# Sample-state update of the retention heads: stacked float32r products replaced by row-tiled fp32 products

A Trainium2 kernel in Tile, reviewed for correctness before it was run.

## The reference

~~~python
import math
import jax, jax.numpy as jnp
from jax import lax
import numpy as np
D_MODEL = 2048
BATCH = 1
SEQ = 256
DEPTH = 1
DEC_BATCH = 8
DEC_SEQ = 8
PAST_LEN = 2048
PAGE_SIZE = 128
MIX_WIDTH = D_MODEL
RET_WIDTH = MIX_WIDTH // 2
CONV_WIDTH = MIX_WIDTH - RET_WIDTH
RET_HEADS = 8
RET_DIM = RET_WIDTH // RET_HEADS
RET_CHUNK = 128
CONV_K = 3
ROPE_BASE = 10000.0
N_MEM = 256
XA_HEADS = 4
XA_DIM = D_MODEL // XA_HEADS
D_FF = -(-8 * D_MODEL // (3 * 256)) * 256
IN_COLS = 4 * RET_WIDTH + 3 * CONV_WIDTH
RMS_EPS = 1e-6
GN_EPS = 1e-5
kernel_name = "hybrid_retention_shortconv_memxattn_step"
def rmsnorm(x, g):
    xf = x.astype(jnp.float32)
    y = xf * lax.rsqrt(jnp.mean(xf * xf, axis=-1, keepdims=True) + RMS_EPS)
    return (y * g.astype(jnp.float32)).astype(x.dtype)
def rotary(x, pos):
    half = x.shape[-1] // 2
    inv = ROPE_BASE ** (-jnp.arange(half, dtype=jnp.float32) / half)
    ang = pos.astype(jnp.float32)[:, None] * inv[None, :]
    cos = jnp.cos(ang)[None, :, None, :]
    sin = jnp.sin(ang)[None, :, None, :]
    x1, x2 = x[..., :half], x[..., half:]
    return jnp.concatenate([x1 * cos - x2 * sin, x1 * sin + x2 * cos], axis=-1)
def retention(q, k, v, s0):
    B, T, H, D = q.shape
    L = RET_CHUNK if T % RET_CHUNK == 0 else T
    n = T // L
    lg = jnp.log(1.0 - 2.0 ** (-5.0 - jnp.arange(H, dtype=jnp.float32)))
    idx = jnp.arange(L, dtype=jnp.float32)
    rel = idx[:, None] - idx[None, :]
    dmask = jnp.exp(jnp.where(rel[None] >= 0, rel[None] * lg[:, None, None], -jnp.inf))
    q_dec = jnp.exp((idx + 1.0)[:, None] * lg[None, :])
    k_dec = jnp.exp((L - 1.0 - idx)[:, None] * lg[None, :])
    chunk_dec = jnp.exp(L * lg)
    def to_chunks(t):
        return jnp.moveaxis(t.reshape(B, n, L, H, D), 1, 0)
    def step(s, inp):
        qc, kc, vc = inp
        scores = jnp.einsum('blhd,bmhd->bhlm', qc, kc) * dmask[None]
        inner = jnp.einsum('bhlm,bmhd->blhd', scores, vc)
        cross = jnp.einsum('blhd,bhde->blhe', qc, s) * q_dec[None, :, :, None]
        s_new = s * chunk_dec[None, :, None, None] + jnp.einsum(
            'blhd,blhe->bhde', kc * k_dec[None, :, :, None], vc)
        return s_new, inner + cross
    s_fin, out = lax.scan(step, s0, (to_chunks(q), to_chunks(k), to_chunks(v)))
    out = jnp.moveaxis(out, 0, 1).reshape(B, T, H, D)
    return out, s_fin
def mixer_sublayer(x, pos, s0, conv_buf, ln_g, w_in, conv_w, gn_g, w_out):
    B, T, _ = x.shape
    h = rmsnorm(x, ln_g)
    z = h @ w_in
    R, C = RET_WIDTH, CONV_WIDTH
    q, k, v, g, bg, cg, hin = jnp.split(
        z, [R, 2 * R, 3 * R, 4 * R, 4 * R + C, 4 * R + 2 * C], axis=-1)
    q = rotary(q.astype(jnp.float32).reshape(B, T, RET_HEADS, RET_DIM), pos)
    k = rotary(k.astype(jnp.float32).reshape(B, T, RET_HEADS, RET_DIM), pos) * (RET_DIM ** -0.5)
    v = v.astype(jnp.float32).reshape(B, T, RET_HEADS, RET_DIM)
    o, s_new = retention(q, k, v, s0.astype(jnp.float32))
    mu = jnp.mean(o, axis=-1, keepdims=True)
    var = jnp.mean(jnp.square(o - mu), axis=-1, keepdims=True)
    on = ((o - mu) * lax.rsqrt(var + GN_EPS)).reshape(B, T, R) * gn_g.astype(jnp.float32)
    ret_out = (jax.nn.silu(g.astype(jnp.float32)) * on).astype(x.dtype)
    u = cg * hin
    u_pad = jnp.concatenate([conv_buf.astype(u.dtype), u], axis=1)
    conv = (conv_w[0] * u_pad[:, :T] + conv_w[1] * u_pad[:, 1:T + 1]
            + conv_w[2] * u_pad[:, 2:T + 2])
    conv_out = bg * conv
    new_buf = u_pad[:, -(CONV_K - 1):]
    mix = jnp.concatenate([ret_out, conv_out], axis=-1) @ w_out
    return x + mix, s_new, new_buf
def memory_kv(mem, ln_mem_g, w_mk, w_mv):
    B, N, _ = mem.shape
    hm = rmsnorm(mem, ln_mem_g)
    mk = (hm @ w_mk).reshape(B, N, XA_HEADS, XA_DIM)
    mv = (hm @ w_mv).reshape(B, N, XA_HEADS, XA_DIM)
    return mk, mv
def memory_xattn_sublayer(x, ln_g, w_xq, w_xo, mk, mv):
    B, T, _ = x.shape
    h = rmsnorm(x, ln_g)
    q = (h @ w_xq).reshape(B, T, XA_HEADS, XA_DIM).astype(jnp.float32)
    s = jnp.einsum('bthd,bnhd->bhtn', q, mk.astype(jnp.float32)) * (XA_DIM ** -0.5)
    p = jax.nn.softmax(s, axis=-1)
    o = jnp.einsum('bhtn,bnhd->bthd', p, mv.astype(jnp.float32)).reshape(B, T, D_MODEL)
    return x + o.astype(x.dtype) @ w_xo
def ffn_sublayer(x, ln_g, w_gate, w_up, w_down):
    h = rmsnorm(x, ln_g)
    return x + (jax.nn.silu(h @ w_gate) * (h @ w_up)) @ w_down
def setup_inputs(seed: int = 0) -> dict:
    key = jax.random.key(seed)
    ks = jax.random.split(key, 24)
    f32 = jnp.float32
    def nrm(k, shape, scale=1.0):
        return jax.random.normal(k, shape, f32) * scale
    def gain(k, shape):
        return 1.0 + 0.05 * jax.random.normal(k, shape, f32)
    return {
        "x_prompt": nrm(ks[0], (BATCH, SEQ, D_MODEL)),
        "x_sample": nrm(ks[1], (DEC_BATCH, DEC_SEQ, D_MODEL)),
        "mem_prompt": nrm(ks[2], (BATCH, N_MEM, D_MODEL)),
        "state_ret": nrm(ks[3], (DEPTH, DEC_BATCH, RET_HEADS, RET_DIM, RET_DIM)),
        "state_conv": nrm(ks[4], (DEPTH, DEC_BATCH, CONV_K - 1, CONV_WIDTH)),
        "cache_mem_k": nrm(ks[5], (DEPTH, DEC_BATCH, N_MEM, XA_HEADS, XA_DIM)),
        "cache_mem_v": nrm(ks[6], (DEPTH, DEC_BATCH, N_MEM, XA_HEADS, XA_DIM)),
        "ln_mix_g": gain(ks[7], (DEPTH, D_MODEL)),
        "w_in": nrm(ks[8], (DEPTH, D_MODEL, IN_COLS), D_MODEL ** -0.5),
        "conv_w": nrm(ks[9], (DEPTH, CONV_K, CONV_WIDTH), CONV_K ** -0.5),
        "ret_gn_g": gain(ks[10], (DEPTH, RET_WIDTH)),
        "w_mix_out": nrm(ks[11], (DEPTH, MIX_WIDTH, D_MODEL), MIX_WIDTH ** -0.5),
        "ln_mem_g": gain(ks[12], (DEPTH, D_MODEL)),
        "ln_xa_g": gain(ks[13], (DEPTH, D_MODEL)),
        "w_xq": nrm(ks[14], (DEPTH, D_MODEL, D_MODEL), D_MODEL ** -0.5),
        "w_mk": nrm(ks[15], (DEPTH, D_MODEL, D_MODEL), D_MODEL ** -0.5),
        "w_mv": nrm(ks[16], (DEPTH, D_MODEL, D_MODEL), D_MODEL ** -0.5),
        "w_xo": nrm(ks[17], (DEPTH, D_MODEL, D_MODEL), D_MODEL ** -0.5),
        "ln_ffn_g": gain(ks[18], (DEPTH, D_MODEL)),
        "w_gate": nrm(ks[19], (DEPTH, D_MODEL, D_FF), D_MODEL ** -0.5),
        "w_up": nrm(ks[20], (DEPTH, D_MODEL, D_FF), D_MODEL ** -0.5),
        "w_down": nrm(ks[21], (DEPTH, D_FF, D_MODEL), D_FF ** -0.5),
        "final_g": gain(ks[22], (D_MODEL,)),
    }
def reference(x_prompt, x_sample, mem_prompt, state_ret, state_conv, cache_mem_k, cache_mem_v,
              ln_mix_g, w_in, conv_w, ret_gn_g, w_mix_out, ln_mem_g, ln_xa_g, w_xq, w_mk, w_mv,
              w_xo, ln_ffn_g, w_gate, w_up, w_down, final_g):
    Bp, Tp, _ = x_prompt.shape
    Bs, Ts, _ = x_sample.shape
    pos_p = jnp.arange(Tp, dtype=jnp.int32)
    pos_s = PAST_LEN + jnp.arange(Ts, dtype=jnp.int32)
    yp, ys = x_prompt, x_sample
    ret_p, ret_s, conv_p, conv_s, mk_p_all, mv_p_all = [], [], [], [], [], []
    for l in range(DEPTH):
        s0_p = jnp.zeros((Bp, RET_HEADS, RET_DIM, RET_DIM), jnp.float32)
        buf0_p = jnp.zeros((Bp, CONV_K - 1, CONV_WIDTH), x_prompt.dtype)
        yp, sp, cp = mixer_sublayer(yp, pos_p, s0_p, buf0_p, ln_mix_g[l], w_in[l], conv_w[l],
                                    ret_gn_g[l], w_mix_out[l])
        ys, ss, cs = mixer_sublayer(ys, pos_s, state_ret[l], state_conv[l], ln_mix_g[l], w_in[l],
                                    conv_w[l], ret_gn_g[l], w_mix_out[l])
        mk_p, mv_p = memory_kv(mem_prompt, ln_mem_g[l], w_mk[l], w_mv[l])
        yp = memory_xattn_sublayer(yp, ln_xa_g[l], w_xq[l], w_xo[l], mk_p, mv_p)
        ys = memory_xattn_sublayer(ys, ln_xa_g[l], w_xq[l], w_xo[l], cache_mem_k[l], cache_mem_v[l])
        yp = ffn_sublayer(yp, ln_ffn_g[l], w_gate[l], w_up[l], w_down[l])
        ys = ffn_sublayer(ys, ln_ffn_g[l], w_gate[l], w_up[l], w_down[l])
        ret_p.append(sp)
        ret_s.append(ss)
        conv_p.append(cp)
        conv_s.append(cs)
        mk_p_all.append(mk_p)
        mv_p_all.append(mv_p)
    y_prompt = rmsnorm(yp, final_g)
    y_sample = rmsnorm(ys, final_g)
    state_ret_prompt = jnp.stack(ret_p)
    state_ret_sample = jnp.stack(ret_s)
    state_conv_prompt = jnp.stack(conv_p)
    state_conv_sample = jnp.stack(conv_s)
    cache_mem_k_prompt = jnp.stack(mk_p_all)
    cache_mem_v_prompt = jnp.stack(mv_p_all)
    return (y_prompt, y_sample, state_ret_prompt, state_ret_sample, state_conv_prompt,
            state_conv_sample, cache_mem_k_prompt, cache_mem_v_prompt)
_drawn_inputs = setup_inputs
def setup_inputs(seed=0):
    import zlib
    import numpy as np
    out = dict(_drawn_inputs(seed))
    spreads = {}
    factors = {'ret_gn_g': 3.284, 'ln_xa_g': 8.0, 'ln_ffn_g': 2.779}
    for name, (base, spread) in spreads.items():
        noise = np.random.default_rng([zlib.crc32(name.encode()), seed]).standard_normal(out[name].shape)
        drawn = base * np.exp(spread * noise) if base else spread * noise
        out[name] = __import__('jax').numpy.asarray(drawn.astype(out[name].dtype))
    for name, factor in factors.items():
        out[name] = (out[name] * factor).astype(out[name].dtype)
    return out
~~~

## The kernel before

This version passed the check below.

Parts that the change does not touch are left out, as marked.

~~~python
from collections import deque
from contextlib import ExitStack
import numpy as np
import concourse.bass as bass
import concourse.tile as tile
from concourse import mybir
from concourse.masks import make_identity
from concourse._compat import with_exitstack
F32 = mybir.dt.float32
F32R = mybir.dt.float32r
AF = mybir.ActivationFunctionType
ALU = mybir.AluOpType
AX = mybir.AxisListType
ENG = mybir.EngineType
PSUM = bass.MemoryType.PSUM
P = 128
D = 2048
KT = D // P
TP = 256
NB, TS = 8, 8
T = TP + NB * TS
NM = 256
H, HD = 8, 128
RW = H * HD
XH, XD = 4, 512
DFF = 5632
PAST = 2048
EPS = 1e-6
GEPS = 1e-5
PADDED = 3 * P
PHASES = ((0, 8), (8, 7), (15, 7))
X_COLS = (256, 256, 512, 512, 512)
RATE_RET = 0.9
US_ROW, US_KV = 0.88, 1.36
KEY_STEP, VALUE_STEP, LANDED = (0.62, 0.70), (3.0, 3.6), 11.0
LN_MIX, LN_XA, LN_FFN, LN_OUT, GN_G, CONV_W = 0, 16, 32, 48, 64, 72
N_ROWS = 96
# ... lines 38 to 40 left out
def shape_constants():
    half = HD // 2
    inv = (10000.0 ** (-np.arange(half) / half)).astype(np.float32)
    pos = np.concatenate([np.arange(TP), np.tile(PAST + np.arange(TS), NB)]).astype(np.float32)
# ... lines 45 to 47 left out
    lg = decays()
    scale = HD ** -0.5
    i = np.arange(TP)
    rel = i[None, :] - i[:, None]
# ... lines 52 to 58 left out
    for h in range(H):
        g = lg[h]
        full = np.where(rel >= 0, np.exp(np.maximum(rel, 0) * g), 0.0) * scale
        ret[h, :, 0:256] = full[0:P]
        ret[h, :, 256:384] = full[P:, P:]
        ret[h, :, 384:512] = np.where(live_s, np.exp(np.maximum(rel_s, 0) * g), 0.0) * scale
        for p in range(2):
            mine = real & (b % 2 == p)
            ret[h, :, 512 + P * p:640 + P * p] = np.where(mine, np.exp((t + 1) * g), 0.0)[None, :]
            ret[h, :, 768 + p] = np.exp((TP - 1 - P * p - row) * g) * scale
        ret[h, :, 770] = np.exp((TS - 1 - t) * g) * scale
    own = np.stack([real & (b % 2 == p) for p in range(2)]
                   + [(row % 32 // TS == n) & (row < 96) for n in range(4)]
                   + [row % 32 == q for q in range(32)], 1)
    return rot.astype(np.float32), ret.astype(np.float32), own.astype(np.float32)
class Weights:
    def __init__(self, nc, raw_pool, part_pool, plan, folded, load_ahead, split_ahead):
# ... lines 76 to 84 left out
    def load_to(self, n):
        while self.loaded < min(n, len(self.plan)):
            w, k0, kc, c0, cc = self.plan[self.loaded]
            raw = self.raw_pool.tile([P, kc, cc], F32, tag="w_raw", name=f"w_raw{self.loaded}")
# ... lines 89 to 95 left out
    def split_to(self, n):
        while self.split < min(n, len(self.subs)):
# ... lines 98 to 101 left out
            hi = self.part_pool.tile([P, kc, cc], F32R, tag="w_hi", name=f"w_hi{self.split}")
            lo = self.part_pool.tile([P, kc, cc], F32R, tag="w_lo", name=f"w_lo{self.split}")
            self.nc.scalar.copy(out=hi, in_=src)
            self.nc.vector.tensor_tensor(out=lo, in0=src, in1=hi.bitcast(F32), op=ALU.subtract)
            self.parts[self.split] = (hi, lo)
            self.split += 1
    def next(self):
# ... lines 109 to 112 left out
        hi, lo = self.parts.pop(n)
        return self.plan[c][1] + s, kc, hi, lo
@with_exitstack
def step_kernel(ctx, tc, a, o):
    nc = tc.nc
    V, S, G, PE, DMA, OUT = nc.vector, nc.scalar, nc.gpsimd, nc.tensor, nc.sync, nc.gpsimd
    lg = decays()
    ctx.enter_context(tc.manual_schedule(engines={ENG.PE, ENG.Activation, ENG.DVE}))
    const = ctx.enter_context(tc.tile_pool(name="const", bufs=1))
    state = ctx.enter_context(tc.tile_pool(name="state", bufs=1))
    wraw = ctx.enter_context(tc.tile_pool(name="wraw", bufs=4))
    wpart = ctx.enter_context(tc.tile_pool(name="wpart", bufs=5))
    small = ctx.enter_context(tc.tile_pool(name="small", bufs=2))
    psacc = ctx.enter_context(tc.tile_pool(name="psacc", bufs=4, space=PSUM))
    psmix = ctx.enter_context(tc.tile_pool(name="psmix", bufs=4, space=PSUM))
    count = [0]
    def uid(s):
        count[0] += 1
        return f"{s}_{count[0]}"
    def acc_tile():
        return psacc.tile([P, 512], F32, tag="acc", name=uid("acc"))
    def mix_tile():
        return psmix.tile([P, 512], F32, tag="mix", name=uid("mix"))
# ... lines 136 to 202 left out
    ident = const.tile([P, P], F32, name="ident")
    make_identity(nc, ident)
    ones = const.tile([P, P], F32, name="ones")
    V.memset(ones, 1.0)
    mean_col = const.tile([P, 1], F32, name="mean_col")
    V.memset(mean_col, 1.0 / D)
    neg_half = const.tile([P, 4], F32, name="neg_half")
    V.memset(neg_half, -0.5)
    gains = const.tile([P, N_ROWS], F32, name="gains")
    own = const.tile([P, 38], F32, name="own")
    const.tile([P, 72], F32, name="fill_c")
    x_res = state.tile([P, KT, T], F32, name="x_res")
    a_hi = state.tile([P, KT, T], F32R, name="a_hi")
    a_lo = state.tile([P, KT, T], F32R, name="a_lo")
    def gain(base, k):
        return gains[:, base + k:base + k + 1]
    def split_gain(hi, lo, src, g):
        S.activation(out=hi, in_=src, func=AF.Copy, scale=g)
        V.scalar_tensor_tensor(out=lo, in0=src, scalar=g, in1=hi.bitcast(F32), op0=ALU.mult,
                               op1=ALU.subtract)
    def split(hi, lo, src):
        S.copy(out=hi, in_=src)
        V.tensor_tensor(out=lo, in0=src, in1=hi.bitcast(F32), op=ALU.subtract)
    def inv_root(out, var, eps):
        n = var.shape[-1]
        v = small.tile([P, n], F32, tag="inv_root", name=uid("inv_root"))
        V.tensor_scalar(out=v, in0=var, scalar1=eps, scalar2=None, op0=ALU.add)
        G.tensor_tensor(out=out, in0=v, in1=neg_half[:, 0:n], op=ALU.pow)
    def across(dst, cols, scale=None):
        diags = []
        for j in range(3):
            n = min(P, T - P * j)
            diag = small.tile([P, P], F32, tag="diag", name=uid("diag"), bufs=3)
            V.tensor_scalar(out=diag[:n, :n], in0=ident[:n, :n], scalar1=cols[:n, j:j + 1],
                            scalar2=scale, op0=ALU.mult, op1=ALU.bypass if scale is None else ALU.mult)
            diags.append(diag)
        yield
        ps = mix_tile()
        for j, diag in enumerate(diags):
            n = min(P, T - P * j)
            PE.matmul(ps[:, P * j:P * j + n], ones[:n, :], diag[:n, :n], start=True, stop=True)
        S.copy(out=dst, in_=ps[:, 0:T])
    def token_stats(*sqs):
        tops = [P, P, T - 2 * P]
        ps = [mix_tile() for _ in tops]
        for i, sq in enumerate(sqs):
            for j, n in enumerate(tops):
                PE.matmul(ps[j][:n, 0:1], sq[:, P * j:P * j + n], mean_col, start=(i == 0),
                          stop=(i == len(sqs) - 1))
        v = small.tile([P, 3], F32, tag="tok_v", name=uid("tok_v"))
        V.memset(v[64:P, 2:3], 1.0)
        for j, n in enumerate(tops):
            V.tensor_scalar(out=v[:n, j:j + 1], in0=ps[j][:n, 0:1], scalar1=EPS, scalar2=None,
                            op0=ALU.add)
        r = small.tile([P, 3], F32, tag="tok_r", name=uid("tok_r"))
        G.tensor_tensor(out=r, in0=v, in1=neg_half[:, 0:3], op=ALU.pow)
        return r
    def add_square(sq, x, first):
        if first:
            S.activation(out=sq, in_=x, func=AF.Square)
        else:
            t = small.tile([P, T], F32, tag="sq_t", name=uid("sq_t"), bufs=1)
            S.activation(out=t, in_=x, func=AF.Square)
            G.tensor_tensor(out=sq, in0=sq, in1=t, op=ALU.add)
    r_tab = const.tile([P, T], F32, name="r_tab")
    sq_sum = const.tile([P, T], F32, name="sq_sum")
    mixer = ExitStack()
    mixc = mixer.enter_context(tc.tile_pool(name="mixc", bufs=1))
    r_sq = mixc.tile([P, T], F32, name="r_sq")
    rot_c = mixc.tile([P, T], F32, name="rot_c")
    rot_s = mixc.tile([P, T], F32, name="rot_s")
    conv0 = mixc.tile([P, 8, 2 * NB], F32, name="conv0")
    loading = ExitStack()
    ld = loading.enter_context(tc.tile_pool(name="ld", bufs=1, side="right"))
    rot = ld.tile([P, 2, T], F32, name="rot")
    conv_buf = ld.tile([2 * NB, RW], F32, name="conv_buf")
    ssq_x = ld.tile([P, 3, len(X_COLS)], F32, name="ssq_x")
    V.memset(ssq_x, 0.0)
    rows = [ld.tile([n, P], F32, name=f"rows{i}") for i, n in enumerate((KT, N_ROWS - KT))]
    DMA.dma_start(out=rows[0], in_=a["ln_mix_g"][0].rearrange("(r c) -> r c", c=P))
    for at, name in ((LN_XA, "ln_xa_g"), (LN_FFN, "ln_ffn_g"),
                     (LN_OUT, "final_g"), (GN_G, "ret_gn_g")):
        src = a[name] if name == "final_g" else a[name][0]
        n = src.shape[0] // P
        OUT.dma_start(out=rows[1][at - KT:at - KT + n, :], in_=src.rearrange("(r c) -> r c", c=P))
    OUT.dma_start(out=rows[1][CONV_W - KT:N_ROWS - KT, :],
                  in_=a["conv_w"][0].rearrange("k (r c) -> (k r) c", c=P))
    x_tok = []
    def load_x():
        c0, cc = sum(X_COLS[:len(x_tok)]), X_COLS[len(x_tok)]
        x = ld.tile([P, 3, cc], F32, name=uid("x_tok"))
# ... lines 294 to 306 left out
    DMA.dma_start(out=rot, in_=a["rot"])
    OUT.dma_start(out=own, in_=a["own"])
    DMA.dma_start(out=conv_buf, in_=a["state_conv"][0].rearrange("b k c -> (b k) c"))
    def put_gains(i):
        n0, n = (0, KT) if i == 0 else (KT, N_ROWS - KT)
        ps = mix_tile()
        PE.transpose(ps[:, 0:n], rows[i], ident[0:n, 0:n])
        V.tensor_copy(out=gains[:, n0:n0 + n], in_=ps[:, 0:n])
    def token_squares():
        for c, x in enumerate(x_tok):
            for j in range(3):
                n = min(P, T - P * j)
                junk = ld.tile([P, 512], F32, tag="junk", name=uid("junk"), bufs=2)
                S.activation(out=junk[:n, 0:X_COLS[c]], in_=x[:n, j, :], func=AF.Square,
                             accum_out=ssq_x[:n, j, c:c + 1])
                yield
    def token_tiles(k0):
# ... lines 324 to 327 left out
        for k in (k0, k0 + 1):
            at = P * k - c0
            ps = mix_tile()
            for j in range(3):
                n = min(P, T - P * j)
                PE.transpose(ps[:, P * j:P * j + n], x_tok[c][:n, j, at:at + P], ident[:n, :n])
            made.append(ps)
        for k, ps in zip((k0, k0 + 1), made):
            S.activation(out=a_hi[:, k, :], in_=ps[:, 0:T], func=AF.Copy, scale=gain(LN_MIX, k))
            V.scalar_tensor_tensor(out=a_lo[:, k, :], in0=ps[:, 0:T], scalar=gain(LN_MIX, k),
                                   in1=a_hi[:, k, :].bitcast(F32), op0=ALU.mult, op1=ALU.subtract)
        def keep():
            S.copy(out=x_res[:, k0, :], in_=made[0][:, 0:T])
            V.tensor_copy(out=x_res[:, k0 + 1, :], in_=made[1][:, 0:T])
        return keep
    def token_norms():
        for _ in range(3):
            yield
        s_x = ld.tile([P, 3], F32, name="s_x")
        V.tensor_reduce(out=s_x, in_=ssq_x, axis=AX.X, op=ALU.add)
        V.tensor_scalar(out=s_x, in0=s_x, scalar1=1.0 / D, scalar2=None, op0=ALU.mult)
        r_x = ld.tile([P, 3], F32, name="r_x")
# ... lines 350 to 356 left out
    def conv_start():
        put_gains(1)
        yield
        ps = mix_tile()
        for c in range(8):
            PE.transpose(ps[:, 16 * c:16 * c + 16], conv_buf[:, P * c:P * c + P],
                         ident[0:16, 0:16])
        V.tensor_copy(out=conv0, in_=ps[:, 0:P].rearrange("p (c n) -> p c n", n=16))
        yield
    def product(xh, xl, nk, rate, k_first=0):
        acc = [acc_tile() for _ in range(2)]
        continue_product(acc, xh, xl, nk, rate, 0, nk, k_first)
        return acc
    def continue_product(acc, xh, xl, nk, rate, k_from, k_to, k_first=0):
        done = k_from
        while done < k_to:
            k, kc, hi, lo = ws.next()
            for kk in range(kc):
                i = k - k_first + kk
                for j in range(2):
                    mm3(acc[j][:, 0:T], hi[:, kk, P * j:P * j + P], lo[:, kk, P * j:P * j + P],
                        xh[:, i, :], xl[:, i, :], i == 0, i == nk - 1)
            done += kc
            tick(rate)
            advance(kc * US_ROW)
    def real16(ap):
        return ap.rearrange("p (j r) -> p j r", r=32)[:, :, 0:16]
    def by16(ap):
        return ap.rearrange("p (j r) -> p j r", r=16)
    with tc.tile_pool(name="ret", bufs=2, reuse_waits="tile") as ret:
        def stacked(x, name):
            t = ret.tile([P, 2, P], F32, tag=name, name=uid(name), bufs=1)
            x = x[:, TP:PADDED].rearrange("p (j r) -> p j r", r=32)[:, :, 0:16]
            for g in range(2):
                G.tensor_copy(out=t[:, g, :].rearrange("p (c j r) -> p c j r", c=4, r=16),
                              in_=x[:, 2 * g:2 * g + 2, :].unsqueeze(1).to_broadcast([P, 4, 2, 16]))
            return t
        def retention_head(h, q, k, v, sg):
            cst = ret.tile([P, 771], F32, tag="ret_c", name=uid("ret_c"), bufs=1)
            DMA.dma_start(out=cst, in_=a["ret"][h])
            s0 = ret.tile([P, NB, HD], F32, tag="s0", name=uid("s0"), bufs=1)
            DMA.dma_start(out=s0, in_=a["state_ret"][0, :, h].rearrange("b d e -> d b e"))
            k4, v4 = stacked(k, "k4"), stacked(v, "v4")
            yield
            ps_k, ps_v, ps_s, ps_w = [mix_tile() for _ in range(4)]
            for i in range(2):
                PE.transpose(ps_k[:, P * i:P * i + P], k[:, P * i:P * i + P], ident)
                PE.transpose(ps_k[:, 256 + P * i:384 + P * i], k4[:, i, :], ident)
            for i in range(3):
                PE.transpose(ps_v[:, P * i:P * i + P], v[:, P * i:P * i + P], ident)
            for i in range(2):
                PE.transpose(ps_w[:, P * i:P * i + P], v4[:, i, :], ident)
            PE.matmul(ps_s[:, 0:256], k[:, 0:P], q[:, 0:256], start=True, stop=True)
            PE.matmul(ps_s[:, 256:384], k[:, P:256], q[:, P:256], start=True, stop=True)
            PE.matmul(ps_s[:, 384:512], k[:, 256:384], q[:, 256:384], start=True, stop=True)
            v_tok = ret.tile([P, 3, HD], F32, tag="v_tok", name=uid("v_tok"), bufs=1)
            S.copy(out=v_tok, in_=ps_v[:, 0:PADDED].rearrange("p (i e) -> p i e", e=HD))
            k_tok = ret.tile([P, 2, HD], F32, tag="k_tok", name=uid("k_tok"), bufs=1)
            for i in range(2):
                S.activation(out=k_tok[:, i, :], in_=ps_k[:, P * i:P * i + P], func=AF.Copy,
                             scale=cst[:, 768 + i:769 + i])
            k_st = ret.tile([P, 2, HD], F32R, tag="k_st", name=uid("k_st"), bufs=1)
            v_st = ret.tile([P, 2, HD], F32R, tag="v_st", name=uid("v_st"), bufs=1)
            kw, vw = (t.rearrange("p (g d) -> p g d", d=HD) for t in (ps_k[:, 256:512], ps_w[:, 0:256]))
            dec = cst[:, 770:771]
            S.activation(out=k_st, in_=kw, func=AF.Copy, scale=dec)
            S.copy(out=v_st, in_=vw)
            V.scalar_tensor_tensor(out=k_st[64:96], in0=kw[64:96], scalar=dec[64:96],
                                   in1=k_st[64:96].bitcast(F32), op0=ALU.mult, op1=ALU.subtract)
            V.tensor_tensor(out=v_st[32:64], in0=vw[32:64], in1=v_st[32:64].bitcast(F32),
                            op=ALU.subtract)
            sc = ret.tile([P, 512], F32, tag="sc", name=uid("sc"), bufs=1)
            V.tensor_tensor(out=sc, in0=ps_s, in1=cst[:, 0:512], op=ALU.mult)
            qm = ret.tile([P, 2, P], F32, tag="qm", name=uid("qm"), bufs=1)
            for p in range(2):
                V.tensor_tensor(out=qm[:, p, :], in0=q[:, 256:384],
                                in1=cst[:, 512 + P * p:640 + P * p], op=ALU.mult)
            yield
            yield
            ps_o = mix_tile()
            PE.matmul(ps_o[:, 0:P], sc[:, 0:P], v_tok[:, 0, :], start=True, stop=True)
            PE.matmul(ps_o[:, P:256], sc[:, P:256], v_tok[:, 0, :], start=True, stop=False)
            PE.matmul(ps_o[:, P:256], sc[:, 256:384], v_tok[:, 1, :], start=False, stop=True)
            PE.matmul(ps_o[:, 256:384], sc[:, 384:512], v_tok[:, 2, :], start=True, stop=False,
                      skip_group_check=True)
            for p in range(2):
                for j in range(4):
                    PE.matmul(ps_o[32 * j:32 * j + 32, 256:384], qm[:, p, 32 * j:32 * j + 32],
                              s0[:, 2 * j + p, :], start=False, stop=(p == 1),
                              tile_position=(0, 32 * j), skip_group_check=True)
            st = ret.tile([P, 3, 6], F32, tag="gn_st", name=uid("gn_st"), bufs=1)
            mv = ret.tile([P, 3, 2], F32, tag="gn_mv", name=uid("gn_mv"))
# ... lines 449 to 452 left out
            rs = ret.tile([P, 3], F32, tag="gn_rs", name=uid("gn_rs"))
            inv_root(rs, mv[:, :, 1], GEPS)
            on = ret.tile([P, 3, HD], F32, tag="on", name=uid("on"), bufs=1)
            for i in range(3):
                V.tensor_scalar(out=on[:, i, :], in0=ps_o[:, P * i:P * i + P],
                                scalar1=mv[:, i, 0:1], scalar2=rs[:, i:i + 1],
                                op0=ALU.subtract, op1=ALU.mult)
            yield
            yield
            ps_p = mix_tile()
            PE.matmul(ps_p[:, 0:HD], k_tok[:, 0, :], v_tok[:, 0, :], start=True, stop=False)
            PE.matmul(ps_p[:, 0:HD], k_tok[:, 1, :], v_tok[:, 1, :], start=False, stop=True)
            sp = ret.tile([P, HD], F32, tag="sp", name=uid("sp"), bufs=1)
            S.copy(out=sp, in_=ps_p[:, 0:HD])
            OUT.dma_start(out=o["ret_p"][0, 0, h], in_=sp)
            ps_t = mix_tile()
            for i in range(3):
                PE.transpose(ps_t[:, P * i:P * i + P], on[:, i, :], ident)
            r = ret.tile([P, T], F32, tag="mixed", name=uid("mixed"))
            V.scalar_tensor_tensor(out=r[:, 0:TP], in0=ps_t[:, 0:TP], scalar=gain(GN_G, h),
                                   in1=sg[:, 0:TP], op0=ALU.mult, op1=ALU.mult)
            V.scalar_tensor_tensor(out=by16(r[:, TP:T]), in0=real16(ps_t[:, TP:PADDED]),
                                   scalar=gain(GN_G, h), in1=by16(sg[:, TP:T]), op0=ALU.mult,
                                   op1=ALU.mult)
            split(b_hi[:, h, :], b_lo[:, h, :], r)
            yield
            sn = ret.tile([P, NB, HD], F32, tag="sn", name=uid("sn"), bufs=1)
            for g in range(2):
                v_own = ret.tile([P, 4, HD], F32R, tag="v_own", name=uid("v_own"), bufs=1)
                V.tensor_tensor(out=v_own, in0=v_st.bitcast(F32)[:, g:g + 1, :].to_broadcast([P, 4, HD]),
                                in1=own[:, 2:6].unsqueeze(2).to_broadcast([P, 4, HD]), op=ALU.mult)
                yield
                yield
                ps_n = mix_tile()
                PE.matmul(ps_n, k_st[:, g, :], v_own.rearrange("p n e -> p (n e)"), start=True,
                          stop=True)
                V.scalar_tensor_tensor(out=sn[:, 4 * g:4 * g + 4, :], in0=s0[:, 4 * g:4 * g + 4, :],
                                       scalar=float(np.exp(TS * lg[h])),
                                       in1=ps_n.rearrange("p (n e) -> p n e", e=HD), op0=ALU.mult,
                                       op1=ALU.add)
            OUT.dma_start(out=o["ret_s"][0, :, h].rearrange("b d e -> d b e"), in_=sn)
            yield
        def rotated(acc, name):
            made, out = [], []
            for ps in acc:
                sw = ret.tile([P, T], F32, tag="sw", name=uid("sw"))
                S.copy(out=sw[0:64, :], in_=ps[64:P, 0:T])
                S.copy(out=sw[64:P, :], in_=ps[0:64, 0:T])
                t1 = ret.tile([P, T], F32, tag="t1", name=uid("t1"))
                V.tensor_tensor(out=t1, in0=ps[:, 0:T], in1=rot_c, op=ALU.mult)
                G.tensor_tensor(out=sw, in0=sw, in1=rot_s, op=ALU.mult)
                r = ret.tile([P, PADDED], F32, tag=name, name=uid(name), bufs=4)
                G.memset(r[:, TP:PADDED], 0.0)
                made.append((r, t1, sw))
                out.append(r)
            def sums():
                yield
                for r, t1, sw in made:
                    V.tensor_tensor(out=r[:, 0:TP], in0=t1[:, 0:TP], in1=sw[:, 0:TP], op=ALU.add)
                    V.tensor_tensor(out=real16(r[:, TP:PADDED]), in0=by16(t1[:, TP:T]),
                                    in1=by16(sw[:, TP:T]), op=ALU.add)
                yield
            background.appendleft(sums())
            return out
        def first_product(acc):
            ps = mix_tile()
            for _ in range(6):
                PE.matmul(ps[:, 0:P], ones, ones, start=True, stop=True)
            S.copy(out=gains[:, 0:1], in_=ones[:, 0:1])
            put_gains(0)
            ws.split_ahead = 1
# ... lines 524 to 537 left out
        for pair in range(4):
# ... lines 539 to 552 left out
            for ps in product(a_hi, a_lo, KT, RATE_RET):
                r = ret.tile([P, PADDED], F32, tag="v", name=uid("v"), bufs=4)
                G.memset(r[:, TP:PADDED], 0.0)
                V.tensor_tensor(out=r[:, 0:TP], in0=ps[:, 0:TP], in1=r_tab[:, 0:TP], op=ALU.mult)
                V.tensor_tensor(out=real16(r[:, TP:PADDED]), in0=by16(ps[:, TP:T]),
                                in1=by16(r_tab[:, TP:T]), op=ALU.mult)
                v.append(r)
            for ps in product(a_hi, a_lo, KT, RATE_RET):
                r = ret.tile([P, T], F32, tag="sg", name=uid("sg"), bufs=4)
                V.tensor_tensor(out=r, in0=ps[:, 0:T], in1=r_tab, op=ALU.mult)
                S.activation(out=r, in_=r, func=AF.Silu)
                sg.append(r)
            drain()
            if pair == 0:
                loading.close()
                hold_b = ctx.enter_context(tc.tile_pool(name="hold_b", bufs=1, side="right",
                                                        reuse_waits="tile"))
                b_hi = hold_b.tile([P, KT, T], F32R, name="b_hi")
                b_lo = hold_b.tile([P, KT, T], F32R, name="b_lo")
                hold_b.tile([P, 8], F32, name="fill_b")
# ... lines 573 to 576 left out
        def tail_of(c, u):
            ends = ret.tile([P, 18], F32, tag="ends", name=uid("ends"))
# ... lines 579 to 582 left out
            yield
            ps = mix_tile()
            PE.transpose(ps[0:18, 0:P], ends, ident)
            tail = ret.tile([18, P], F32, tag="tail", name=uid("tail"))
            S.copy(out=tail, in_=ps[0:18, 0:P])
            cs = slice(P * c, P * c + P)
            OUT.dma_start(out=o["conv_p"][0, 0, :, cs], in_=tail[0:2, :])
            OUT.dma_start(out=o["conv_s"][0].rearrange("b k c -> (b k) c")[:, cs],
                          in_=tail[2:18, :])
            yield
        def taps(c, u, us, r):
            rs = r[:, TP:T].rearrange("p (b t) -> p b t", t=TS)
            for n in range(3):
                w = gain(CONV_W, 8 * n + c)
                for dst, src in ((r[:, 0:TP], u[:, n:n + TP]), (rs, us[:, :, n:n + TS])):
                    if n == 0:
                        V.tensor_scalar(out=dst, in0=src, scalar1=w, scalar2=None, op0=ALU.mult)
                    else:
                        V.scalar_tensor_tensor(out=dst, in0=src, scalar=w, in1=dst, op0=ALU.mult,
                                               op1=ALU.add)
            V.tensor_tensor(out=r, in0=r, in1=r_tab, op=ALU.mult)
            yield
        for pair in range(4):
            cg = []
            for ps in product(a_hi, a_lo, KT, 1.0):
                r = ret.tile([P, T], F32, tag="sg", name=uid("cg"), bufs=4)
# ... lines 609 to 611 left out
            for i, ps in enumerate(product(a_hi, a_lo, KT, 1.0)):
                c = 2 * pair + i
                u = ret.tile([P, n_u], F32, tag="u", name=uid("u"))
# ... lines 615 to 624 left out
                r = ret.tile([P, T], F32, tag="q", name=uid("cv"), bufs=4)
# ... lines 626 to 628 left out
            for i, ps in enumerate(product(a_hi, a_lo, KT, 1.0)):
                r = ret.tile([P, T], F32, tag="mixed", name=uid("mixed"))
# ... lines 631 to 634 left out
    def residual(g, acc, base, hi, lo):
        for i, ps in enumerate(acc):
            m = 2 * g + i
            V.tensor_tensor(out=x_res[:, m, :], in0=x_res[:, m, :], in1=ps[:, 0:T], op=ALU.add)
            if base is not None:
                split_gain(hi[:, m, :], lo[:, m, :], x_res[:, m, :], gain(base, m))
                add_square(sq_sum, x_res[:, m, :], m == 0)
    def norm_table(scale=None):
        for _ in range(3):
            yield
        r = token_stats(sq_sum)
        for _ in range(2):
            yield
        yield from across(r_tab, r, scale)
        yield
    with tc.tile_pool(name="att", bufs=1, reuse_waits="tile") as att:
        q_p = att.tile([P, KT - 4, TP], F32, name="q_p")
        q_s = att.tile([P, KT, 80], F32, name="q_s")
        G.memset(q_s[:, :, 64:80], 0.0)
        pts = att.tile([P, 2, 2, P], F32, name="pts")
        r_mem = att.tile([P, 2], F32, name="r_mem")
        ssq_mem = att.tile([P, 2, 4], F32, name="ssq_mem")
# ... lines 657 to 659 left out
        def slot():
            return att.tile([P, 1024], F32, tag="slot", name=uid("slot"), bufs=9)
        def misc_tile():
            return att.tile([P, 512], F32, tag="misc", name=uid("misc"), bufs=2)
        def q_room(i):
            return q_p[:, 4 * i:4 * i + 4, :].rearrange("p k t -> p (k t)")
        g_mem = att.tile([P, KT], F32, name="g_mem")
        DMA.dma_start(out=g_mem, in_=a["ln_mem_g"][0].rearrange("(p k) -> p k", p=P))
# ... lines 668 to 695 left out
        def fetch_memory(i):
            t = slot().rearrange("p (n c) -> p n c", n=2)
            for n in range(2):
                at = 64 * i + 32 * n
                OUT.dma_start(out=t[:, n, :], in_=a["mem_prompt"][0, at:at + 32, :]
                              .rearrange("q (d c) -> d q c", d=4))
            return t
        xq_begun, xq_done, heads_ready = [], [], [0]
        def memories():
# ... lines 705 to 712 left out
            for i, t in enumerate(raw):
# ... lines 714 to 716 left out
                for n in range(2):
                    yield 2.0
                    S.activation(out=misc_tile(), in_=t[:, n, :], func=AF.Square,
                                 accum_out=ssq_mem[:, i // 2, 2 * (i % 2) + n:2 * (i % 2) + n + 1])
                used[0] -= i < 3
                yield 4.0
                V.tensor_tensor(out=kt, in0=kt, in1=g_mem.unsqueeze(1).unsqueeze(3)
                                .to_broadcast([P, 2, KT, 32]), op=ALU.mult)
                turned.append(kt)
                yield 4.0
            ps = mix_tile()
            for n in range(4):
                PE.matmul(ps[32 * n:32 * n + 32, 0:2], own[:, 6:38], ssq_mem[:, :, n], start=True,
                          stop=True, tile_position=(0, 32 * n), skip_group_check=True)
            s_mem = att.tile([P, 2], F32, name="s_mem")
            V.tensor_scalar(out=s_mem, in0=ps[:, 0:2], scalar1=1.0 / D, scalar2=None, op0=ALU.mult)
# ... lines 733 to 743 left out
        def transposes(kv):
            ps = mix_tile()
            for d in range(2):
                for n in range(2):
                    PE.transpose(ps[:, NM * d + P * n:NM * d + P * n + P],
                                 kv[:, n, P * d:P * d + P], ident)
            return ps
        def exponents(ps, tag):
            sv = ps.rearrange("p (t n) -> p t n", n=NM)
            mx = att.tile([P, 2], F32, tag="mx" + tag, name=uid("mx"))
            V.tensor_reduce(out=mx, in_=sv, axis=AX.X, op=ALU.max, negate=True)
            e = misc_tile().rearrange("p (t n) -> p t n", n=NM)
            sm = att.tile([P, 2], F32, tag="sm" + tag, name=uid("sm"))
            for i in range(2):
                S.activation(out=e[:, i, :], in_=sv[:, i, :], func=AF.Exp, bias=mx[:, i:i + 1],
                             scale=1.0, accum_out=sm[:, i:i + 1])
            rc = att.tile([P, 2], F32, tag="rc" + tag, name=uid("rc"))
            V.reciprocal(out=rc, in_=sm)
            return e, rc
        def part(ap, r, p):
            return ap.rearrange("p (j r) -> p j r", r=r)[:, :, 8 * p:8 * p + 8]
        def turn_keys():
            kts = []
            for _ in range(4):
# ... lines 768 to 772 left out
                yield 2.4
            return kts
        def sample_scores(h, ss, p, kts):
            for d in range(4):
                for j in range(4):
                    PE.matmul(ss[32 * j:32 * j + 32, NM * p:NM * p + NM]
                              .rearrange("q (n c) -> q n c", c=32),
                              q_s[:, 4 * h + d, 16 * j:16 * j + 32], kts[j][:, :, d, :],
                              start=(d == 0), stop=(d == 3), tile_position=(0, 32 * j),
                              skip_group_check=True)
        def samples():
            for h in range(XH):
                ss = None
                for p in range(2):
                    kts = yield from turn_keys()
                    while heads_ready[0] <= h:
                        yield 1.0
                    ss = ss or mix_tile()
                    sample_scores(h, ss, p, kts)
                    used[0] -= 4
                    yield 1.0
                e, rc = exponents(ss, "s")
                V.tensor_tensor(out=rc, in0=rc, in1=own[:, 0:2], op=ALU.mult)
                V.tensor_scalar(out=e[:, 0, :], in0=e[:, 0, :], scalar1=rc[:, 0:1], scalar2=None,
                                op0=ALU.mult)
                V.scalar_tensor_tensor(out=e[:, 0, :], in0=e[:, 1, :], scalar=rc[:, 1:2],
                                       in1=e[:, 0, :], op0=ALU.mult, op1=ALU.add)
                yield 6.0
                ps = mix_tile()
                for n in range(2):
                    PE.transpose(ps[:, P * n:P * n + P], e[:, 0, P * n:P * n + P], ident)
                for p in range(2):
                    for n in range(2):
# ... lines 806 to 809 left out
                for p in range(2):
# ... lines 811 to 813 left out
                    while clock[0] < vs[3][1] + LANDED:
                        yield 0.5
                    os = os or mix_tile()
                    for n in range(2):
                        for j in range(4):
                            PE.matmul(os[32 * j:32 * j + 32, :], pts[:, n, p, 32 * j:32 * j + 32],
                                      vs[j][0][:, n, :], start=(p == 0 and n == 0),
                                      stop=(p == 1 and n == 1), tile_position=(0, 32 * j),
                                      skip_group_check=True)
                        yield 1.0
                    used[0] -= 4
                osb = misc_tile()
                S.copy(out=osb, in_=os)
                yield 2.0
                if xq_done:
# ... lines 829 to 832 left out
        def sample_outputs(h, osb):
            ps = mix_tile()
            for d in range(4):
                PE.transpose(ps[:, P * d:P * d + P], osb[:, P * d:P * d + P], ident)
# ... lines 837 to 915 left out
        for h in range(XH):
            for dst, prompt_part in ((o["mk"], prompt_scores), (o["mv"], prompt_values)):
# ... lines 918 to 924 left out
                kv = att.tile([P, 2, XD], F32, tag="kv", name=uid("kv"), bufs=1)
# ... lines 926 to 939 left out
    with tc.tile_pool(name="ffn", bufs=2, reuse_waits="tile") as ffn:
        y = ffn.tile([P, 3, D], F32, name="y", bufs=1)
        for n, (p0, npair) in enumerate(PHASES):
            last = n == len(PHASES) - 1
            for pair in range(npair):
                gate = []
                for ps in product(b_hi, b_lo, KT, 1.0):
                    g = ffn.tile([P, T], F32, tag="gate", name=uid("gate"), bufs=4)
                    V.tensor_tensor(out=g, in0=ps[:, 0:T], in1=r_tab, op=ALU.mult)
                    s = ffn.tile([P, T], F32, tag="silu", name=uid("silu"), bufs=4)
# ... lines 950 to 956 left out
            for g in range(8):
# ... lines 958 to 963 left out
                for m in ms:
                    if g < 7:
                        add_square(sq_sum, x_res[:, m, :], m == 0)
                    else:
                        sqs.append(ffn.tile([P, T], F32, tag="gate", name=uid("sq"), bufs=4))
# ... lines 969 to 974 left out
                xg = [ffn.tile([P, T], F32, tag="xg", name=uid("xg")) for _ in ms]
# ... lines 976 to 999 left out
_INS = ["x_prompt", "x_sample", "mem_prompt", "state_ret", "state_conv", "cache_mem_k",
# ... lines 1001 to 1003 left out
_OUTS = [
# ... lines 1005 to 1008 left out
def kernel(**inputs):
# ... lines 1010 to 1015 left out
    for name, v in given.items():
        arrays[f"in_{name}_dram"] = v
        ins[name] = nc.dram_tensor(f"in_{name}_dram", v.shape, mybir.dt.from_np(v.dtype),
                                   kind="ExternalInput").ap()
    for name, shape in _OUTS:
        outs[name] = nc.dram_tensor(f"out_{name}_dram", shape, F32, kind="ExternalOutput").ap()
# ... lines 1022 to 1026 left out
~~~

## The change

The new state of the eight sample sequences needs, for each sequence, the product of its eight decayed keys with its eight values. The change drops the stacked copies and the hi/lo float32r parts. It transposes the padded sample tokens once, scales the keys by their decay on ScalarE, and masks the values into an even and an odd copy with `own[:, 0:2]`. Four fp32 matmuls of 32 rows each, one per row tile of the array and each into its own PSUM bank, then give two sequences apiece. This removes the GpSimd copies, five of the seven transposes' special cases, several SBUF tiles and some yields.

~~~diff
--- before.py
+++ after.py
@@ -383,49 +383,32 @@
         return ap.rearrange("p (j r) -> p j r", r=32)[:, :, 0:16]
     def by16(ap):
         return ap.rearrange("p (j r) -> p j r", r=16)
     with tc.tile_pool(name="ret", bufs=2, reuse_waits="tile") as ret:
-        def stacked(x, name):
-            t = ret.tile([P, 2, P], F32, tag=name, name=uid(name), bufs=1)
-            x = x[:, TP:PADDED].rearrange("p (j r) -> p j r", r=32)[:, :, 0:16]
-            for g in range(2):
-                G.tensor_copy(out=t[:, g, :].rearrange("p (c j r) -> p c j r", c=4, r=16),
-                              in_=x[:, 2 * g:2 * g + 2, :].unsqueeze(1).to_broadcast([P, 4, 2, 16]))
-            return t
         def retention_head(h, q, k, v, sg):
             cst = ret.tile([P, 771], F32, tag="ret_c", name=uid("ret_c"), bufs=1)
             DMA.dma_start(out=cst, in_=a["ret"][h])
             s0 = ret.tile([P, NB, HD], F32, tag="s0", name=uid("s0"), bufs=1)
             DMA.dma_start(out=s0, in_=a["state_ret"][0, :, h].rearrange("b d e -> d b e"))
-            k4, v4 = stacked(k, "k4"), stacked(v, "v4")
-            yield
-            ps_k, ps_v, ps_s, ps_w = [mix_tile() for _ in range(4)]
-            for i in range(2):
+            yield
+            ps_k, ps_v, ps_s = [mix_tile() for _ in range(3)]
+            for i in range(3):
                 PE.transpose(ps_k[:, P * i:P * i + P], k[:, P * i:P * i + P], ident)
-                PE.transpose(ps_k[:, 256 + P * i:384 + P * i], k4[:, i, :], ident)
             for i in range(3):
                 PE.transpose(ps_v[:, P * i:P * i + P], v[:, P * i:P * i + P], ident)
-            for i in range(2):
-                PE.transpose(ps_w[:, P * i:P * i + P], v4[:, i, :], ident)
             PE.matmul(ps_s[:, 0:256], k[:, 0:P], q[:, 0:256], start=True, stop=True)
             PE.matmul(ps_s[:, 256:384], k[:, P:256], q[:, P:256], start=True, stop=True)
             PE.matmul(ps_s[:, 384:512], k[:, 256:384], q[:, 256:384], start=True, stop=True)
             v_tok = ret.tile([P, 3, HD], F32, tag="v_tok", name=uid("v_tok"), bufs=1)
             S.copy(out=v_tok, in_=ps_v[:, 0:PADDED].rearrange("p (i e) -> p i e", e=HD))
-            k_tok = ret.tile([P, 2, HD], F32, tag="k_tok", name=uid("k_tok"), bufs=1)
-            for i in range(2):
+            k_tok = ret.tile([P, 3, HD], F32, tag="k_tok", name=uid("k_tok"), bufs=1)
+            for i in range(3):
                 S.activation(out=k_tok[:, i, :], in_=ps_k[:, P * i:P * i + P], func=AF.Copy,
                              scale=cst[:, 768 + i:769 + i])
-            k_st = ret.tile([P, 2, HD], F32R, tag="k_st", name=uid("k_st"), bufs=1)
-            v_st = ret.tile([P, 2, HD], F32R, tag="v_st", name=uid("v_st"), bufs=1)
-            kw, vw = (t.rearrange("p (g d) -> p g d", d=HD) for t in (ps_k[:, 256:512], ps_w[:, 0:256]))
-            dec = cst[:, 770:771]
-            S.activation(out=k_st, in_=kw, func=AF.Copy, scale=dec)
-            S.copy(out=v_st, in_=vw)
-            V.scalar_tensor_tensor(out=k_st[64:96], in0=kw[64:96], scalar=dec[64:96],
-                                   in1=k_st[64:96].bitcast(F32), op0=ALU.mult, op1=ALU.subtract)
-            V.tensor_tensor(out=v_st[32:64], in0=vw[32:64], in1=v_st[32:64].bitcast(F32),
-                            op=ALU.subtract)
+            v_own = ret.tile([P, 2, HD], F32, tag="v_own", name=uid("v_own"), bufs=1)
+            for p in range(2):
+                S.activation(out=v_own[:, p, :], in_=ps_v[:, 256:384], func=AF.Copy,
+                             scale=own[:, p:p + 1])
             sc = ret.tile([P, 512], F32, tag="sc", name=uid("sc"), bufs=1)
             V.tensor_tensor(out=sc, in0=ps_s, in1=cst[:, 0:512], op=ALU.mult)
             qm = ret.tile([P, 2, P], F32, tag="qm", name=uid("qm"), bufs=1)
             for p in range(2):
@@ -476,21 +459,19 @@
                                    op1=ALU.mult)
             split(b_hi[:, h, :], b_lo[:, h, :], r)
             yield
             sn = ret.tile([P, NB, HD], F32, tag="sn", name=uid("sn"), bufs=1)
-            for g in range(2):
-                v_own = ret.tile([P, 4, HD], F32R, tag="v_own", name=uid("v_own"), bufs=1)
-                V.tensor_tensor(out=v_own, in0=v_st.bitcast(F32)[:, g:g + 1, :].to_broadcast([P, 4, HD]),
-                                in1=own[:, 2:6].unsqueeze(2).to_broadcast([P, 4, HD]), op=ALU.mult)
-                yield
-                yield
-                ps_n = mix_tile()
-                PE.matmul(ps_n, k_st[:, g, :], v_own.rearrange("p n e -> p (n e)"), start=True,
-                          stop=True)
-                V.scalar_tensor_tensor(out=sn[:, 4 * g:4 * g + 4, :], in0=s0[:, 4 * g:4 * g + 4, :],
+            ps_n = [mix_tile() for _ in range(4)]
+            for j in range(4):
+                rows = slice(32 * j, 32 * j + 32)
+                PE.matmul(ps_n[j][:, 0:256], k_tok[rows, 2, :],
+                          v_own[rows].rearrange("p n e -> p (n e)"), start=True, stop=True,
+                          tile_position=(32 * j, 0), skip_group_check=True)
+            for j in range(4):
+                V.scalar_tensor_tensor(out=sn[:, 2 * j:2 * j + 2, :], in0=s0[:, 2 * j:2 * j + 2, :],
                                        scalar=float(np.exp(TS * lg[h])),
-                                       in1=ps_n.rearrange("p (n e) -> p n e", e=HD), op0=ALU.mult,
-                                       op1=ALU.add)
+                                       in1=ps_n[j][:, 0:256].rearrange("p (n e) -> p n e", e=HD),
+                                       op0=ALU.mult, op1=ALU.add)
             OUT.dma_start(out=o["ret_s"][0, :, h].rearrange("b d e -> d b e"), in_=sn)
             yield
         def rotated(acc, name):
             made, out = [], []
~~~

## The check

The check is the build for the chip, then a run in the instruction-level simulator with its race detector on. The run must end, and the outputs must be finite and agree with the reference within bounds. The ways it can end:

A. it passes
B. a data race: two accesses to the same memory (SBUF, PSUM or DRAM) that nothing orders, a PSUM bank conflict among them
C. a semaphore race: a wait that different increments can meet, or an increment or clear that is not ordered with a wait and can change what the wait sees
D. deadlock or hang: instructions wait on each other for ever, whether the build finds the cycle, the simulator stops, or the run times out
E. NaN or inf turns up in an output or on the way
F. wrong values: finite, but they differ from the reference by more than the check allows
G. a read of memory that was never written or still holds another tile's data, or an access out of bounds
H. the build refuses the kernel: no space, an operand or instruction that the hardware rules do not allow, or a check of the builder such as low-precision accumulation
I. the chip stops the program with an error

## The review, before the run

**PSUM slots, the main risk.** `ps_n = [mix_tile() for _ in range(4)]` asks for all four `mix` slots at once.
- The old first stage did the same with `ps_k, ps_v, ps_s, ps_w`, so the pool has already served four together.
- There is no `yield` between the four matmuls and their four readers, so no other generator can come in between.
- `ps_o`, `ps_p`, `ps_t` and the tiles in `tail_of` and `across` are filled and read within one step. Their readers come earlier in the fixed PE/ACT/DVE order, so each slot wait is on earlier work.
- Tiles held across yields (`ss`, `os`) belong to the later `att` block. The `made` pair of `token_tiles` belongs to the load phase, before any head has its q, k and v.

**Row tiles and banks.** Different row tiles must not write one bank together, as the Trainium skill page "PSUM — Partial Sum Buffer" says. Here `ps_n[j]` is a [P, 512] fp32 tile, exactly one 2 KiB bank, and four tiles with four bufs give four banks. `start=True` clears only its own bank, and DVE reads only columns 0:256, which were written. DVE reading `ps_n[0]` while PE writes `ps_n[1]` touches different banks.

**Operand rules.** `k_tok[rows, 2, :]` is [32, 128] and `v_own[rows]` flattens to [32, 256]. Both are F32 and both start at partition 32j, which agrees with `tile_position=(32 * j, 0)`. The output starts at partition 0, so column 0 fits. Row 96 is the least familiar position. The Trainium skill page "TensorE: Matmul & The Clock Gate" lists 0/32/64/96 and a measured four-row packing. Tiled fp32 matmuls already exist here, by column, in the `qm`/`s0` product.

**Indices.** Row 32j + r holds sequence 2j + r//8 for r < 16. The unchanged cross term pairs `qm[:, p, 32 * j:...]` with `s0[:, 2 * j + p, :]`, which confirms it. `own[:, p]` is `real & (b % 2 == p)`, so matmul j yields sequences 2j and 2j+1 in order (p, e). They go to `sn[:, 2 * j:2 * j + 2, :]` with the same slice of `s0`. All eight sequences are written.

**Decay.** `k_tok` loops over i = 0..2 with scale columns 768, 769 and 770. Column 770 is exp((TS-1-t)g)·scale, and `cst` has 771 columns. The same `t` drives the `qm` factors in this row layout. Padding rows have k = 0 and a finite factor, and `own` is zero there too.

**Uninitialised reads.** `G.memset(r[:, TP:PADDED], 0.0)` fills the gaps of k and v before `real16` is written. `ps_k` and `ps_v` are read only in 0:384, all of it transposed into. `own` is loaded early, and Tile orders ScalarE's read behind that DMA.

**Buffer reuse.** `k_tok` (bufs=1) now lives to the last stage, and `v_own` from the first to the last. The old `k_st`, `v_st` and `s0` had that same span with bufs=1, so heads already run one after another. The next head's ScalarE writes wait for PE work that is earlier in program order.

**Space.** Per partition, 4 KiB of `k4`, `v4`, `k_st` and `v_st` go, `v_own` halves to 1 KiB and `k_tok` grows by 512 B. The pool shrinks by 4608 B.

**Names.** `rows` is local to `retention_head`; `put_gains` still sees the outer list. No visible line still uses `k_st`, `v_st`, `ps_w` or `stacked`.

**Pacing.** Each head has four fewer yields. It ends sooner, so `sg`, `q` and `mixed` slots are released earlier, and `drain()` covers the rest.

**Numerics.** Plain fp32 replaces a float32r hi/lo product, so precision does not fall. DVE takes one PSUM input per instruction.

The place that deserves the least trust is the fp32 matmul at `tile_position=(96, 0)`, as the shown code has no earlier row-tiled matmul.

A 0.89, B 0.02, C 0.005, D 0.02, E 0.005, F 0.02, G 0.01, H 0.025, I 0.005
Forecast: A

## The result

The version passed the check.

## An earlier try

An earlier version of this change failed with a data race:

~~~text
PsumBankConflict: PSUM bank conflict (core 0): PE WRITE(mix_93_1175) and the earlier PE WRITE(mix_93_1175) both use PSUM bank 5, partitions 0-31, and nothing orders them: the earlier instruction is PE instruction #574 and engine PE is only synchronized with PE instructions through #532. PSUM collision: two Tensor Engine matmuls from different row tiles (stationary operands at SBUF partitions 0 and 32, tiling mode 32x128) write the same PSUM bank quadrant (partitions 0-127 and 0-127) without ordering. The PE array runs different row tiles of one tiling mode concurrently; on trn2 this is NRT error 1004 (PSUM_COLLISION) at 4 or more fp32 columns per matmul and silently wrong sums at 1-2 columns. Order the two with a semaphore wait, or put them on different banks. (neuron-cc's scheduler fences such pairs, in a pass concourse does not run; Tile serializes the accesses to each PSUM bank.)
Prior Instruction I-1177 :  PE Matmult out=[dt.float32@mix_93_1175_set:[[512, 128], [1, 256]]] in=[dt.float32@v_own_79_1036_set:[[256, 32], [1, 256]], dt.float32@k_tok_78_1032_set+256:[[384, 32], [1, 128]]] start_tensor_calc=True stop_tensor_calc=True tile_size=(32, 128) tile_position=(0, 0) 
[cut]
~~~

From that version to this one:

~~~diff
--- before.py
+++ after.py
@@ -454,29 +454,29 @@
             r = ret.tile([P, T], F32, tag="mixed", name=uid("mixed"))
             V.scalar_tensor_tensor(out=r[:, 0:TP], in0=ps_t[:, 0:TP], scalar=gain(GN_G, h),
                                    in1=sg[:, 0:TP], op0=ALU.mult, op1=ALU.mult)
             V.scalar_tensor_tensor(out=by16(r[:, TP:T]), in0=real16(ps_t[:, TP:PADDED]),
                                    scalar=gain(GN_G, h), in1=by16(sg[:, TP:T]), op0=ALU.mult,
                                    op1=ALU.mult)
             split(b_hi[:, h, :], b_lo[:, h, :], r)
             yield
             sn = ret.tile([P, NB, HD], F32, tag="sn", name=uid("sn"), bufs=1)
-            ps_n = [mix_tile() for _ in range(2)]
+            ps_n = [mix_tile() for _ in range(4)]
             for j in range(4):
                 rows = slice(32 * j, 32 * j + 32)
-                PE.matmul(ps_n[j // 2][:, 256 * (j % 2):256 * (j % 2) + 256], k_tok[rows, 2, :],
+                PE.matmul(ps_n[j][:, 0:256], k_tok[rows, 2, :],
                           v_own[rows].rearrange("p n e -> p (n e)"), start=True, stop=True,
                           tile_position=(32 * j, 0), skip_group_check=True)
-            for g in range(2):
-                V.scalar_tensor_tensor(out=sn[:, 4 * g:4 * g + 4, :], in0=s0[:, 4 * g:4 * g + 4, :],
+            for j in range(4):
+                V.scalar_tensor_tensor(out=sn[:, 2 * j:2 * j + 2, :], in0=s0[:, 2 * j:2 * j + 2, :],
                                        scalar=float(np.exp(TS * lg[h])),
-                                       in1=ps_n[g].rearrange("p (n e) -> p n e", e=HD), op0=ALU.mult,
-                                       op1=ALU.add)
+                                       in1=ps_n[j][:, 0:256].rearrange("p (n e) -> p n e", e=HD),
+                                       op0=ALU.mult, op1=ALU.add)
             OUT.dma_start(out=o["ret_s"][0, :, h].rearrange("b d e -> d b e"), in_=sn)
             yield
         def rotated(acc, name):
             made, out = [], []
             for ps in acc:
                 sw = ret.tile([P, T], F32, tag="sw", name=uid("sw"))
                 S.copy(out=sw[0:64, :], in_=ps[64:P, 0:T])
                 S.copy(out=sw[64:P, :], in_=ps[0:64, 0:T])
                 t1 = ret.tile([P, T], F32, tag="t1", name=uid("t1"))
~~~

## Which parts matter

Each of these was run through the same check:

- the change without its part at lines 387 to 393 (from `def stacked(x, name):`) of the kernel before: passed the check

## Why

**One bank per row tile.** This place decides the outcome. `ps_n = [mix_tile() for _ in range(4)]` gives each of the four matmuls its own [P, 512] fp32 tile, and such a tile fills one PSUM bank. The matmuls have `tile_position=(32 * j, 0)`, so they sit in four row tiles of the array, and nothing makes one wait for another. They need no order, because no two of them write the same bank.

The earlier try shows the slip. It had two tiles and wrote `ps_n[j // 2][:, 256 * (j % 2):256 * (j % 2) + 256]`. The reported prior instruction has `tile_position=(0, 0)`, so 32j is 0 and j is 0. The second has its stationary operand at partition 32, so j is 1. Both have j // 2 = 0 and hence one tile, at columns 0:256 and 256:512. The message says both use "PSUM bank 5" and "nothing orders them". The columns are disjoint, but that did not help, because the conflict is per bank and quadrant. The diff between the two versions changes only the tile count, the output slices and the matching reader loop, so the bank assignment is what separates failure from pass.

**Slots.** Four live `mix` tiles are the whole pool. The older first stage also took four (`ps_k, ps_v, ps_s, ps_w`) and passed. No `yield` stands between the four matmuls and the four `scalar_tensor_tensor` reads, so no other generator can ask for a slot in between. Among the previous holders in this head, `ps_p` and `ps_t` are read by `S.copy(out=sp, ...)` and by the two writes of `r`, all earlier in code. A fifth tile needed before the first read would have stalled PE, and so could a tile of another generator still held across a `yield`; neither was run.

**Which sequence goes where.** Row 32j + r holds sequence 2j + r // 8 for r below 16. `v_own[:, p, :]` is scaled by `own[:, p:p + 1]`, which keeps only sequences of parity p. Matmul j therefore yields 2j and 2j + 1, which land in `sn[:, 2 * j:2 * j + 2, :]` beside the same slice of `s0`. The old `4 * g` slices take four sequences at once; with four tiles, a reader kept that way would also take columns 256:512 of a tile, which no matmul here writes (not run).

**Decay and padding.** `k_tok` takes columns 768, 769 and 770 of `cst`. The last is filled by `ret[h, :, 770] = np.exp((TS - 1 - t) * g) * scale`. The gap columns of k and v are cleared by `G.memset(r[:, TP:PADDED], 0.0)`, so the transposes carry zeros there. Without that clear, bytes that this tile never wrote would be read (not run).

**Reuse across heads.** `k_tok` and `v_own` have `bufs=1` and live to the last stage. The replaced `k_st` and `v_st` had the same span under `bufs=1`, so the change adds no new overlap of heads.

**What the runs leave open.** The run without the removal at lines 387 to 393 also passed. With its calls gone, `stacked` is dead code, so removing it does not bear on correctness. No run isolates the four yields dropped per head, or the step from float32r parts to plain fp32. Speed was not shown either.

## On a chip

The page "TensorE: Matmul & The Clock Gate" of the Trainium skill reports four-row packing measured on trn2 and lists row position 96, but it does not give the dtype of that run. Nothing shown runs these fp32 row tiles on a chip, so their timing and numerics there stay open.

## The review in hindsight

The forecast was right. The deciding step was the paragraph on row tiles and banks: "four tiles with four bufs give four banks". It named the rule that the earlier try broke and closed it with the tile count, without seeing that try.

The review placed its least trust in "the fp32 matmul at `tile_position=(96, 0)`". The earlier try shows that the bank assignment was the more fragile place. B got only 0.02, which fits this version, since the counted banks left little room for a conflict.

There is one real flaw in the intent: "five of the seven transposes' special cases" does not match the code. The old stage made nine transposes per head there: two of k, two of `k4`, three of v and two of `v4`. The new one makes six.

The remark that tiles such as `ss`, `os` and `made` cannot be live together with a head rests on block order in partly omitted code; the pass agrees with it.

## What to carry to other kernels

When a matmul is split into row tiles, count the PSUM banks: each row tile that may run beside another of the same tiling mode and writes the same quadrants needs its own bank, or a wait or an explicit drain between the two. Disjoint columns of one bank are not enough, and in the earlier try here Tile put no wait between two matmuls from different row tiles into one tile. Giving each row tile a bank can take the whole pool, so check next that every reader comes before the next request for a slot.
